# A change to a kernel

A Trainium2 kernel in raw Bass. Each change is traced through the code before it is run; then its result is given, and at the end why.

## The inputs

From the reference program:

~~~python
D_MODEL = 1024
BATCH = 1
SEQ = 512
DEPTH = 2
MLA_HEADS = 4
QK_NOPE_DIM = 128
QK_ROPE_DIM = 64
QK_HEAD_DIM = QK_NOPE_DIM + QK_ROPE_DIM
V_HEAD_DIM = 128
Q_LORA_RANK = 256
KV_LORA_RANK = 128
ROPE_THETA = 10000.0
SB_HEADS = 4
SB_HEAD_DIM = 128
D_FF = 2816
CONV_WIDTH = 3
BLOCK_Q = 128
SUB = 16
N_SUB = BLOCK_Q // SUB
EPS = 1e-6
N_MOD = 6
MLA_WIDTH = MLA_HEADS * V_HEAD_DIM
SB_WIDTH = SB_HEADS * SB_HEAD_DIM
IN_SPLITS = (Q_LORA_RANK, KV_LORA_RANK, QK_ROPE_DIM, SB_WIDTH, SB_WIDTH, SB_WIDTH, D_MODEL, D_MODEL)
D_IN = sum(IN_SPLITS)
IN_SPLIT_POINTS = [sum(IN_SPLITS[:i + 1]) for i in range(len(IN_SPLITS) - 1)]
CTX_LEN = 256
GRID_W = 64
N_MIXERS = 2
N_HEADS = 16
N_KV_HEADS = 4
HEAD_DIM = D_MODEL // N_HEADS
KV_GROUP = N_HEADS // N_KV_HEADS
ROPE_PAIRS_PER_AXIS = HEAD_DIM // 4
Q_BLOCK = 128
CONV_WIDTH_2 = 31
CONV_PAD = CONV_WIDTH_2 // 2
D_FF_2 = (((8 * D_MODEL + 2) // 3 + 255) // 256) * 256
N_CONV_LAYERS = (DEPTH + N_MIXERS - 1) // N_MIXERS
def setup_inputs(seed=0):
    out = dict(first_inputs(seed))
    for name, value in second_inputs(seed + 1).items():
        if name != "x":
            out[name + "_2"] = value
    return out
def setup_inputs(seed=0):
    import zlib
    import numpy as np
    out = dict(_drawn_inputs(seed))
    spreads = {}
    factors = {'g_norm1': 8.0,
     'b_in': 6.863,
     'g_q_lat': 8.0,
     'g_kv_lat': 8.0,
     'g_q_head': 8.0,
     'g_k_head': 8.0,
     'g_norm2': 6.708,
     'b_conv': 6.88,
     'conv_b_pw1_2': 64.0,
     'conv_b_dw_2': 200.0,
     'conv_ln_g_2': 23.632,
     'conv_ln_b_2': 64.0,
     'conv_b_pw2_2': 64.0,
     'attn_q_g_2': 64.0,
     'attn_k_g_2': 64.0,
     'ctx_2': 4.085,
     'c_ctx_2': 4.177,
     'b_mod_2': 8.0,
     'norm_g_2': 6.834,
     'conv_w_pw1_2': 2.775,
     'conv_w_dw_2': 2.767,
     'attn_wq_2': 2.731,
     'attn_wk_2': 2.722}
    for name, (base, spread) in spreads.items():
        noise = np.random.default_rng([zlib.crc32(name.encode()), seed]).standard_normal(out[name].shape)
        drawn = base * np.exp(spread * noise) if base else spread * noise
        out[name] = __import__('jax').numpy.asarray(drawn.astype(out[name].dtype))
    for name, factor in factors.items():
        out[name] = (out[name] * factor).astype(out[name].dtype)
    return out
~~~

## The kernel

This version passes the check below. Parts that the changes do not touch are left out, as marked.

~~~python
import math
import numpy as np
import concourse.bass as bass
from concourse import mybir
ALU = mybir.AluOpType
ACT = mybir.ActivationFunctionType
AX = mybir.AxisListType
F32 = mybir.dt.float32
F32R = mybir.dt.float32r
I32 = mybir.dt.int32
P = 128
EPS = 1e-6
# ... lines 13 to 18 left out
        self.at = {}
# ... lines 20 to 22 left out
        self.squares, self.square_free = [], {}
        self.h_reader, self.h_before = [None], {}
        self.tmp_slot = {}
    def mark(self, name, *event, by=1):
        self.raised[name] = self.raised.get(name, 0) + by
        assert (name, event) not in self.at, (name, event)
        self.at[name, event] = self.raised[name]
        return self.sems[name], by
    def ready(self, name, *event):
        if self.known is None:
            return self.sems[name], self.at.get((name, event), 1)
        return self.sems[name], self.known[name, event]
def constants(theta, rope_half, seq, grid_w, pairs):
    i = np.arange(P)
    cols, at = [], {}
    def put(name, a):
        at[name] = (sum(c.shape[1] for c in cols), a.shape[1])
# ... lines 40 to 55 left out
    pair = (i % 64) // 2
    where = np.where((pair < pairs)[:, None], (t // grid_w)[None, :], (t % grid_w)[None, :]).astype(np.float32)
# ... lines 58 to 60 left out
def write(nc, a, out, tally):
    mark, ready = tally.mark, tally.ready
    _, SEQ, D = a["x"].shape
    CTX = a["ctx_2"].shape[1]
    DEPTH = a["w_in"].shape[0]
    KD = D // P
# ... lines 67 to 75 left out
    TAPS = a["conv_w_dw_2"].shape[1]
    QUADS = 4
    PAD = TAPS // 2
    CUTS = np.cumsum([0, 256, 128, 64, 512, 512, 512, D, D]).tolist()
    C_QL, C_KV, C_KR, C_Q, C_K, C_V, C_GM, C_GS, _ = CUTS
# ... lines 81 to 92 left out
    def vector(name, src, n, dup=False):
        row = vec_at[name] = sum(r[1] for r in vec_rows)
# ... lines 95 to 121 left out
    VEC = sum(r[1] for r in vec_rows)
    VT = -(-VEC // P)
    vcols = sb("vcols", [VEC])
    def vec(name, i=0, n=1):
        c = vec_at[name] + i
        return vcols[:, c:c + n]
    def const(name, lo=0, n=None):
        c, w = CST[name]
        return cst[:, c + lo:c + (w if n is None else lo + n)]
    KB = 1024
    small = sb("small", [48])
    tap_cols = sb("tap_cols", [4, QUADS, KD])
# ... lines 134 to 137 left out
    hl_base = nc.sbuf_base
# ... lines 139 to 144 left out
    SQ = [sb(f"sq{i}", [SEQ]) for i in range(2)]
# ... lines 146 to 159 left out
    def at(name, kb, shape, dt=F32):
        size = int(np.prod(shape)) * 4
        assert kb * KB + size <= 80 * KB, name
        return nc.alloc_sbuf_tensor_at(name, [P, *shape], dt, offset=int(base + kb * KB))
# ... lines 164 to 198 left out
    SPAN = SEQ + PAD + CTX
    C_AT = SEQ + PAD
    PE_FIRST = TAPS - 4 * QUADS
    def pe_from(j):
        return PE_FIRST
    JT = [nc.alloc_sbuf_tensor_at(f"both_tmp{i}", [P, SPAN], F32, offset=int(kc_base + 3136 * i)) for i in range(TM)]
    TMP = {**{("one", i): x for i, x in enumerate(TB)}, **{("both", i): x for i, x in enumerate(JT)}}
    SL = [nc.alloc_sbuf_tensor_at(f"both_gate{i}", [P, BOTH], F32, offset=int(tmp_base + 4 * BOTH * i)) for i in range(2)]
# ... lines 207 to 213 stand in the diff
    YB = at("YB", 24, [KD, BOTH])
    vt_c = [at(f"vt_c{i}", 16 + i, [CTX]) for i in range(2)]
    KT = (SEQ + CTX) // P
    q_parts = at("q_parts", 0, [2 * KD, SEQ], F32R)
    k_hi, k_lo = at("k_hi", 32, [KVH, SEQ + CTX], F32R), at("k_lo", 44, [KVH, SEQ + CTX], F32R)
    v_parts = at("v_parts", 56, [KT, KVH, 3, HD], F32R)
    heads_in = [at(f"heads_in{i}", 74 + 2 * i, [SEQ]) for i in range(3)] + [spare]
    p2 = [nc.alloc_sbuf_tensor_at(f"p2{i}", [P, SEQ + CTX], F32, offset=int(hl_base + 8 * KB + 3 * KB * i)) for i in range(2)]
# ... lines 222 to 236 left out
    PS = nc.alloc_psum_tensor("PS", [P, 8, 512], F32)
# ... lines 238 to 240 left out
    for row, n, src, dup in vec_rows:
        while n:
# ... lines 243 to 250 left out
            row, n = row + k, n - k
    for n in (["bank_full%d" % b for b in range(8)] + ["bank_free%d" % b for b in range(8)]
              + ["raw_in%d" % r for r in range(RAW)]
              + ["w0_in%d" % i for i in range(KD)] + SIGNALS):
        tally.sems[n] = nc.alloc_semaphore(n)
    bank_of, use_of, uses = tally.banks, {}, {}
    holder, turn_of = {}, {"work": 0}
    slabs, split_no, release = [], {}, {}
    def full(job):
        return ready("bank_full%d" % bank_of[job], *job)
    def free(job):
        return tally.sems["bank_free%d" % bank_of[job]], use_of[job]
    def fill(job):
        return mark("bank_full%d" % bank_of[job], *job)
    def empty(job):
        return tally.sems["bank_free%d" % bank_of[job]], 1
    def bank(job, n=SEQ):
        if n > SEQ:
            return banks2(job, n)
        return PS[:, bank_of[job], 0:n]
# ... lines 271 to 294 left out
    WARM = 8
    def by_pool(key):
        return key[0] in BLOCK_1_SLABS or key[0:2] == ("dn", 1)
    def low_ready(key):
        return ready("w_low_pool" if by_pool(key) else "w_low", key)
    block_cm = nc.Block()
    block = block_cm.__enter__()
# ... lines 302 to 308 stand in the diff
            if ring in ("work", "pair"):
                size = 2 if ring == "pair" else 1
                b = turn_of["work"]
                b += b % size
                b %= 6
                turn_of["work"] = (b + size) % 6
            else:
                b, size = {"stat": 6, "mod": 7}[ring], 1
            begin_at(job, b, size)
# ... lines 318 to 338 left out
        def gemm(job, w, xh, xl, n, cols=slice(0, P), start=True, stop=True, each=None):
# ... lines 340 to 346 left out
        def linear(job, key, src, n):
# ... lines 348 to 350 left out
            gemm(job, w, Hh, Hl, n).then_inc(*fill(job))
            release[key] = full(job)
            mods()
        def both(job, w, i, cols, x, c, first, last, streams="xc"):
# ... lines 355 to 359 left out
        def linear_both(job, src, c_tag, kind="split"):
# ... lines 361 to 366 left out
            mm.then_inc(*fill(job))
            release[job] = full(job)
        def linear_pair_both(tag, *two):
# ... lines 370 to 377 left out
            for s, t in (("x", tag), ("c", c_tag)):
                for i in range(KD):
                    pe.wait_ge(*ready("h_low", t, i))
                    for (job, _, _), w in zip(two, ws):
                        mm = both(job, w, i, slice(0, P), (Hh[:, i, :], Hl[:, i, :]), (hc[0][:, i, :], hc[1][:, i, :]),
                                  i == 0, i == KD - 1, s)
                        if s == "c" and i == KD - 1:
                            mm.then_inc(*fill(job))
                            release[job] = full(job)
        def linear_pair(tag, n, *two):
# ... lines 388 to 393 left out
            for i in range(KD):
                pe.wait_ge(*ready("h_low", tag, i))
                for (job, _, _), w in zip(two, ws):
                    mm = three(bank(job, n), w[0][:, i, :], w[1][:, i, :], Hh[:, i, 0:n], Hl[:, i, 0:n],
                               i == 0, i == KD - 1)
                    if i == KD - 1:
                        mm.then_inc(*fill(job))
# ... lines 401 to 403 left out
        def stat(job, parts, n, matrix="ones"):
            for ev, lo, hi, first, final in parts:
                if first:
                    begin(job, "stat" if stream(job) == "x" else "mod")
                pe.wait_ge(*ready("squares", ev))
# ... lines 409 to 412 left out
                if final:
                    mm.then_inc(*fill(job))
                    tally.square_free[ev] = lambda: full(job)
                else:
                    mm.then_inc(*mark("squares_used", ev))
                    tally.square_free[ev] = lambda ev=ev: ready("squares_used", ev)
        def token_stat(job, part, n, first, final):
            for t in range(n // P):
# ... lines 421 to 431 stand in the diff
                                      const("ident"))
                mm.then_inc(*fill(job))
            keep_warm(fill_in[1])
        def summed_stat(tag, c, n):
            job, ev = ("ss", tag), (tag, c)
            if c > 0:
                i = len(tally.squares) % 2
                tally.squares.append(ev)
                tally.square_free[ev] = lambda: ready("sums", ev)
            if c == KD - 1:
                begin(job, "stat" if stream(job) == "x" else "mod")
                pe.wait_ge(*ready("sums", (tag, c - 1)))
                token_stat(job, STATS[stream(job)][0], n, True, False)
# ... lines 445 to 450 stand in the diff
            else:
                stat(("ss", tag), [((tag, c), 0, P, c == 0, c == KD - 1)], n)
            if c == KD - 1 and tag in WARM_AFTER:
                keep_warm(WARM_AFTER[tag])
        def norm_stats(tag, c):
# ... lines 456 to 462 stand in the diff
            if holder.get(b):
                pe.wait_ge(*free(holder[b]))
            holder[b] = None
            for _ in range(count):
                pe.matmul(PS[:, b, :], const("ident"), cst[:, 0:512], start=True, stop=True)
# ... lines 468 to 486 left out
        def mod_total(block_of):
# ... lines 488 to 494 left out
            mm.then_inc(*fill(job))
# ... lines 496 to 503 left out
        def mod_turn(block_of):
            job = ("mod_t", *block_of)
            begin(job)
            pe.wait_ge(*free(("mod", *block_of)))
            for q in range(4):
                mm = pe.transpose(bank(job)[:, q * P:(q + 1) * P], mod_row[:, q * P:(q + 1) * P], const("ident"))
            mm.then_inc(*fill(job))
        def mods():
            pace[0] += 1
            if queue and pace[0] % pace[1] == 0:
                what, block_of, r = queue.pop(0)
                if what == "rows":
                    pe.wait_ge(*ready("mod_w_in", block_of, r))
                    mm = mod_rows(block_of, r, mod_w)
                    if r == KD - 1:
                        mm.then_inc(*fill(("mod", *block_of)))
# ... lines 520 to 532 left out
        def load_x(s):
            n = NS[s]
            for c in range(KD):
# ... lines 536 to 541 left out
                mm.then_inc(*fill(job))
        def to_tokens(job, src):
# ... lines 544 to 546 left out
            mm.then_inc(*fill(job))
        def last_turns(j):
            tag = ("post", ("ffn", 1, "x"))
            job, ev = ("ss", tag), (tag, j)
# ... lines 551 to 560 left out
            if j == KD - 1:
                begin(job, "stat")
                pe.wait_ge(*ready("sums", (tag, j - 1)))
                pe.wait_ge(*ready("squares", ev))
# ... lines 565 to 568 left out
                mm.then_inc(*fill(job))
# ... lines 570 to 582 left out
        def ffn_both():
            tag, w2 = ("f", 0, "x"), a["ffn_w2_2"][0]
            for lo, hi in F_GROUPS:
# ... lines 586 to 592 left out
                for j in range(KD):
# ... lines 594 to 604 left out
                    mm.then_inc(*fill(job))
# ... lines 606 to 610 left out
        def down(name, w_src, half, n, stat_tag, after=None):
            for j in range(KD):
# ... lines 613 to 624 left out
                mm.then_inc(*fill(job))
# ... lines 626 to 631 left out
            if half == 1 and stat_tag:
                norm_stat(stat_tag, KD - 1, n)
                token_rows(stat_tag)
        def conv_both():
            for j in range(KD):
                w = {x: a["conv_w_pw1_2"][0, :, c0 + j * P:c0 + (j + 1) * P] for x, c0 in (("a", 0), ("g", D))}
                if j == 0:
                    linear_pair_both(("n", 0, "x"), *((("pw1" + x, "x", j), w[x], "split") for x in "ag"))
                else:
# ... lines 641 to 660 stand in the diff
                if j > 1:
                    linear_both(("pw2", "x", j), pw2(j), ("ln", "c"))
# ... lines 663 to 682 stand in the diff
        def attention_inputs():
            tag, c_tag = ("n", 1, "x"), ("n", 1, "c")
            wk = lambda p: a["attn_wk_2"][0, :, p * P:(p + 1) * P]
            linear_pair_both(tag, *((("k2", "x", p), wk(p), "split") for p in range(2)))
            jobs = attention_jobs
# ... lines 688 to 703 left out
        def head_stat(one):
# ... lines 705 to 709 left out
            pe.matmul(bank(job), const("swap_pair"), head_in(one)[:, :], start=True, stop=True).then_inc(*fill(job))
        def ctx_key_stat(g):
            stat(("ss", "k2", "c", g), [(("k2", "c", g), 0, P, True, True)], CTX, "blocks")
        def values_turned(job, n):
# ... lines 714 to 719 left out
            mm.then_inc(*fill(("turned", *job)))
# ... lines 721 to 731 left out
        def up_latents(l):
# ... lines 733 to 735 left out
            for h in range(HEADS):
# ... lines 737 to 739 left out
                three(bank(job), w[0][:, 0, c], w[1][:, 0, c], kv_h[:, :], kv_l[:, :], True, True).then_inc(*fill(job))
            wv = [x[:, 0, :].rearrange("p (h two c) -> p h two c", h=HEADS, two=2)[:, :, 1, :] for x in w]
            for t in range(QT):
# ... lines 743 to 747 left out
                pe.matmul(o, kv_h[:, tile], wv[1], start=False, stop=True, skip_group_check=True)\
                  .then_inc(*fill(job))
            release[key] = full(job)
            W = NOPE + ROPE
            for pair in range(2):
# ... lines 753 to 759 left out
                for h in range(2):
                    job = ("qn", l, 2 * pair + h)
                    begin(job)
                    gemm(job, w, ql_h, ql_l, SEQ, slice(h * P, (h + 1) * P)).then_inc(*fill(job))
                job = ("qr", l, pair)
                begin(job)
                gemm(job, w, ql_h, ql_l, SEQ, slice(2 * P, 3 * P)).then_inc(*fill(job))
                release[key] = full(job)
        def stick_scores(l, h):
            for job, kbs in zip([("z", l, h, i) for i in range(3)], ((0,), (1, 3), (2,))):
# ... lines 770 to 778 left out
                mm.then_inc(*fill(job))
# ... lines 780 to 1029 left out
    def first_slab(tag):
        return {"n1": ("kv", tag[1]), "n2": ("up", tag[1], 0, 0), "f": ("up1", *tag[1:], 0), "ln": ("pw2", tag[1], 0),
                "n": (("pw1a", "k2")[tag[1]] if tag[0] == "n" else "", tag[-1], 0)}[tag[0]]
# ... lines 1033 to 1043 left out
    def _(dve):
# ... lines 1045 to 1050 left out
        sr, newton = {"x": None, "c": None}, {"x": None, "c": None}
        tmp_free, tmp_n = {}, {"one": 0, "both": 0}
        def after(inst, name, *event):
            inst.then_inc(*mark(name, *event))
            return tally.sems[name], tally.at[name, event]
        def own(inst):
            chain_n[0] += 1
            return after(inst, "dve_chain", chain_n[0])
        def ahead(key):
            for k, i in slabs_ahead(key, done):
                mod_work(done[0])
                if by_pool(k):
                    continue
                src, high = halves(slab_of[k], raw[number[k] % RAW], Wh[i])
                _, low = halves(slab_of[k], raw[number[k] % RAW], Wl[i])
                dve.wait_ge(*ready("w_high", k))
                dve.tensor_tensor(low, src, high.bitcast(F32), ALU.subtract).then_inc(*mark("w_low", k))
# ... lines 1068 to 1106 left out
        def tmp(event, ring="one"):
# ... lines 1108 to 1113 left out
        def rstd(job, n, count):
            s = stream(job)
            tag, by_token = job[1], job[1] in BY_TOKEN
            v, y, t, r = (TOKENS if by_token else STATS)[s]
            n = n // P if by_token else n
            sums_over[job] = count, newton[s]
            dve.wait_ge(*ready("stat_ln", job))
            if newton[s]:
                dve.wait_ge(*newton[s])
            dve.tensor_scalar(v[:, 0:n], bank(job, n), 1.0 / count, EPS, ALU.mult, ALU.add).then_inc(*empty(job))
            dve.wait_ge(*free(job))
            dve.wait_ge(*ready("stat_y", job))
            done_ = own(dve.tensor_tensor(t[:, 0:n], y[:, 0:n], y[:, 0:n], ALU.mult))
            dve.wait_ge(*done_)
            done_ = own(dve.scalar_tensor_tensor(t[:, 0:n], v[:, 0:n], -0.5, t[:, 0:n], ALU.mult, ALU.mult))
            dve.wait_ge(*done_)
            if sr[s] and not by_token:
                dve.wait_ge(*sr[s])
            root_ = dve.scalar_tensor_tensor(r[:, 0:n], t[:, 0:n], 1.5, y[:, 0:n], ALU.add, ALU.mult)
            done_ = after(root_, "stat_r", tag) if by_token else own(root_)
            dve.wait_ge(*done_)
            newton[s] = done_
        def sum_squares(tag, c):
            if 0 < c < KD - 1:
                s, ev = stream(("ss", tag)), (tag, c)
# ... lines 1139 to 1144 left out
        def scaled(o, x, g, n, rows=slice(0, P), s="x", r=None):
            return dve.scalar_tensor_tensor(o, x, g, STATS[s][3][rows, 0:n] if r is None else r, ALU.mult, ALU.mult)
        def norm_to_h(tag, n, g, sh, gains=None, ring="one"):
# ... lines 1148 to 1161 left out
            for c in range(KD):
                slot[c], o = tmp(("h", tag, c), ring)
                one = scaled(o[:, 0:n], XS[s][:, c, 0:n], g(c), n, s=s, r=bank(("r", tag), n) if by_token else None)
                if by_token:
                    one.then_inc(*(empty(("r", tag)) if c == KD - 1 else mark("h_pre", tag, c)))
# ... lines 1167 to 1171 left out
        def norms_to_h(kind, l, ring="both"):
# ... lines 1173 to 1194 left out
        def post_norm(tag, n, src, gg, ring="one"):
            s = tag[-1]
            row, prev = ("r", ("post", tag)), None
            dve.wait_ge(*full(row))
            x = XS[s]
            def add(c, i, t):
# ... lines 1201 to 1203 left out
            for c in range(KD):
# ... lines 1205 to 1208 left out
                else:
                    t.then_inc(*empty(row))
# ... lines 1211 to 1220 left out
        def conv_both():
# ... lines 1222 to 1226 left out
            def gate(j):
# ... lines 1228 to 1232 left out
                if j >= 2:
                    dve.wait_ge(*ready("shifted", j - 2, 3, 3))
                dve.scalar_tensor_tensor(u[:, PAD:PAD + SEQ], bank(a_), b, SL[j % 2][:, 0:SEQ], ALU.add, ALU.mult)
                dve.scalar_tensor_tensor(u[:, C_AT + PAD:C_AT + PAD + CTX], bank(a_, BOTH)[:, SEQ:], b, SL[j % 2][:, SEQ:],
                                         ALU.add, ALU.mult).then_inc(*empty(a_))
                dve.wait_ge(*free(a_))
            def add_pe_taps(j, own_taps):
                dve.wait_ge(*own_taps)
                dve.wait_ge(*full(("taps", j)))
                dve.tensor_tensor(CV[:, j, :], CV[:, j, :], bank(("taps", j), SPAN), ALU.add).then_inc(*empty(("taps", j)))
            gate(0)
            for j in range(KD):
# ... lines 1245 to 1249 left out
                for tap in range(2, pe_from(j)):
                    if tap == 5 and j > 0:
                        add_pe_taps(j - 1, own_taps)
                    if tap in (4, 8) and j + 1 < KD:
                        ahead(("pw1a" if tap == 4 else "pw1g", "x", j + 1))
                    dve.wait_ge(*t[tap % 2])
                    t[tap % 2] = own(dve.scalar_tensor_tensor(accs[tap % 2], u[:, tap:tap + SPAN], vec("w_dw", tap * KD + j),
                                                              accs[tap % 2], ALU.mult, ALU.add))
                dve.wait_ge(*t[0])
                dve.wait_ge(*t[1])
# ... lines 1260 to 1267 stand in the diff
                for c in range(KD):
                    ins = dve.scalar_tensor_tensor(CV[:, c, where[s]], bank(job, n), -1.0 / D, CV[:, c, where[s]],
                                                   ALU.mult, ALU.add)
                    ins.then_inc(*(empty(job) if c == KD - 1 else mark("centred", s, c)))
# ... lines 1272 to 1282 stand in the diff
            for j in range(KD):
                ahead(("pw2", "x", j))
                for s in ("x", "c"):
                    sum_squares(("post", ("conv", s)), j - 1)
            post_norms(("conv",), 0, 8)
        def post_norms(tag, l, what):
            for s in ("x", "c"):
                rstd(("ss", ("post", (*tag, s))), NS[s], D)
# ... lines 1291 to 1293 left out
        def ffn_both():
            norms_to_h("f", 0)
            for lo, hi in F_GROUPS:
                for f in range(lo, hi):
# ... lines 1298 to 1303 left out
                    dve.tensor_tensor(o[:, 0:BOTH], SL[f % 2][:, :], bank(u3, BOTH), ALU.mult).then_inc(*empty(u3))
                    dve.wait_ge(*ready("g_high", "both", f))
                    low_of(gb_l[:, f - lo, :], gb_h[:, f - lo, :], i, BOTH, "g_low", "both", f)
                for j in range(KD):
# ... lines 1308 to 1313 left out
                    if lo > 0:
                        dve.wait_ge(*full(job))
                        dve.wait_ge(*free(("dn_both", 0, j)))
                        dve.tensor_tensor(YB[:, j, :], YB[:, j, :], bank(job, BOTH), ALU.add).then_inc(*empty(job))
            post_norms(("ffn", 0), 0, 9)
        def ffn_2(l, s):
# ... lines 1320 to 1322 left out
            for half in range(2):
                for f in range(half * FH, (half + 1) * FH):
# ... lines 1325 to 1330 left out
                    dve.tensor_tensor(o[:, 0:n], sl[f % 2][:, 0:n], bank(u3, n), ALU.mult).then_inc(*empty(u3))
                    dve.wait_ge(*ready("g_high", *name, f))
                    low_of(g_l[:, f % FH, 0:n], g_h[:, f % FH, 0:n], i, n, "g_low", *name, f)
                for j in range(KD):
# ... lines 1335 to 1337 left out
                    if half == 1:
# ... lines 1339 to 1341 left out
                        dve.tensor_tensor(Y[:, j, 0:n], Y[:, j, 0:n], bank(job, n), ALU.add).then_inc(*empty(job))
# ... lines 1343 to 1345 left out
        def y_to_tokens(j):
            job = ("yt", j)
            dve.wait_ge(*full(job))
            dve.tensor_copy(YT[:, :, j * P:(j + 1) * P], bank(job).rearrange("p (t c) -> p t c", c=P)).then_inc(*empty(job))
        def last_norm():
# ... lines 1351 to 1354 left out
            dve.tensor_scalar(v, PS[:, bank_of[job], 0:QT], 1.0 / D, EPS, ALU.mult, ALU.add).then_inc(*empty(job))
# ... lines 1356 to 1369 left out
        def copy_tokens(job, n):
# ... lines 1371 to 1373 left out
            dve.tensor_copy(dst[:, :, c * P:(c + 1) * P], bank(job, n).rearrange("p (t c) -> p t c", c=P))\
               .then_inc(*empty(job))
        def rope(job, buf, n):
            dve.wait_ge(*full(job))
            i, o = tmp(("rope", job))
            dve.tensor_tensor(o[:, 0:n], bank(job, n), turnS[:, 0:n], ALU.mult).then_inc(*empty(job))
# ... lines 1380 to 1434 left out
        def vec_columns(tiles):
            for v0 in range(tiles[0], tiles[-1] + 1, 4):
                job = ("vec", v0)
                lo, hi = v0 * P, min(v0 + 4, tiles[-1] + 1) * P
                hi = min(hi, VEC)
# ... lines 1440 to 1503 left out
        for l in range(DEPTH):
# ... lines 1505 to 1641 left out
            for half in range(2):
                for f in range(half * FH, (half + 1) * FH):
                    ups = [("up", l, s, f) for s in range(2)]
                    tok = [None, None]
                    for tap in (1, 0):
                        for s in range(2):
# ... lines 1648 to 1652 left out
                            lag = 2 - tap
# ... lines 1654 to 1685 left out
        for n in range(len(tiles) + 10):
# ... lines 1687 to 1704 left out
            if 0 <= n - 5 < len(tiles):
# ... lines 1706 to 1710 left out
                if n % 2 == 0:
                    dve.wait_ge(*ready("pt2_high", "ctx", u))
                    dve.tensor_tensor(pt2_lo[u % 2][:, QT:, :], bank(("pt2_ctx", u)).rearrange("p (k c) -> p k c", k=KT - QT),
                                      pt2_hi[u % 2][:, QT:, :].bitcast(F32), ALU.subtract).then_inc(*empty(("pt2_ctx", u)))
# ... lines 1715 to 1726 left out
    def _(act):
# ... lines 1728 to 1731 left out
        def own(inst):
            chain_n[0] += 1
            inst.then_inc(*mark("act_chain", chain_n[0]))
            return tally.sems["act_chain"], chain_n[0]
        def ahead(key):
            for k, i in slabs_ahead(key, done):
                n = number[k]
                src, high = halves(slab_of[k], raw[n % RAW], Wh[i])
                act.wait_ge(*ready("raw_in%d" % (n % RAW), k))
                if done[0] >= WS:
                    act.wait_ge(*release[keys[done[0] - WS]])
                act.activation(high, src, ACT.Copy).then_inc(*mark("w_high", k))
        table_set = [None]
        def ln_and_exp():
            if table_set[0] != LN_AND_EXP:
                act.preload_act_table_set(LN_AND_EXP)
                table_set[0] = LN_AND_EXP
        def silu(o, src, **kw):
            table_set[0] = None
            return act.activation(o, src, ACT.Silu, **kw)
        def evict(job, o, n, func=ACT.Copy, bias=None, scale=1.0):
# ... lines 1753 to 1756 left out
            act.activation(o, bank(job, n), func, scale=scale, **kw).then_inc(*empty(job))
        def square(event, src, n, rows=slice(0, P), bias=0.0):
            if event[1] == KD - 2 and ("ss", event[0]) in sums_over:
                ln_and_exp()
            if event[0] in SUMMED and event[1] == 0:
# ... lines 1762 to 1764 left out
                act.activation(STATS[stream(job)][0][:, 0:n], src, ACT.Square, bias=bias).then_inc(*mark("squares", event))
# ... lines 1766 to 1768 left out
            if i >= 2:
                act.wait_ge(*tally.square_free[tally.squares[i - 2]]())
            act.activation(SQ[i % 2][rows, 0:n], src, ACT.Square, bias=bias).then_inc(*mark("squares", event))
# ... lines 1772 to 1790 left out
        def norm_to_h(tag, n, sh, between=None):
# ... lines 1792 to 1794 left out
            if tally.h_before.get(tag):
                act.wait_ge(*full(tally.h_before[tag]))
            if between:
                between()
            for c in range(KD):
                act.wait_ge(*(free(("r", tag)) if tag in BY_TOKEN and c == KD - 1 else ready("h_pre", tag, c)))
# ... lines 1801 to 1811 left out
        def conv_both():
            norms_to_h("n", 0, lambda c: free(("x_t", "c", c)))
            for j in range(KD):
                ahead(("pw1a", "x", j))
                ahead(("pw1g", "x", j))
# ... lines 1817 to 1834 stand in the diff
            for j in range(KD):
                job = ("pw2", "x", j)
                ahead(job)
                act.wait_ge(*full(job))
                for x, lo, hi in (("x", 0, SEQ), ("c", SEQ, BOTH)):
                    square((("post", ("conv", x)), j), bank(job, BOTH)[:, lo:hi], hi - lo, bias=vec("b_pw2", j))
                evict(job, YB[:, j, :], BOTH, ACT.Identity, vec("b_pw2", j))
# ... lines 1842 to 1846 left out
        def ffn_both():
            norms_to_h("f", 0, lambda c: ready("x_new", ("conv", "c"), c))
            for lo, hi in F_GROUPS:
                for f in range(lo, hi):
# ... lines 1851 to 1857 left out
                    if f == lo and lo > 0:
                        act.wait_ge(*full(("dn_both", F_GROUPS[F_GROUPS.index((lo, hi)) - 1][0], KD - 1)))
# ... lines 1860 to 1873 left out
        def ffn_2(l, s):
# ... lines 1875 to 1905 left out
            act.activation(y, PS[:, bank_of[job], 0:QT], ACT.Ln, scale=1.0 / D, bias=const("eps")).then_inc(*mark("stat_ln", job))
# ... lines 1907 to 2176 left out
    def _(pool):
        for i, (o, src) in enumerate(pieces[1]):
            pool.dma_start(o, src).then_inc(*mark("vec_in_rest", *([i] if i + 1 < len(pieces[1]) else []), by=16))
# ... lines 2180 to 2188 left out
        for g in range(4):
            for i in range(4):
                one = pool.tensor_copy(tap_cols[32 * i:32 * i + 32, g, :, :],
                                       w_dw[32 * g:32 * g + 32, PE_FIRST + i:PE_FIRST + i + 4 * QUADS - 3:4, :])
                one.then_inc(*mark("tap_cols", g, i))
                pool.wait_ge(*ready("tap_cols", g, i))
        pool.wait_ge(*full(("dn", 1, DEPTH - 1, "x", 1, KD - 1)))
        for j in range(KD):
            if j >= 2:
                pool.wait_ge(*full(("taps", j - 2)))
            w = tap_cols[:, :, :, j].rearrange("p g q -> p q g").unsqueeze(3).broadcast_to([P, QUADS, 4, 32])
            fold = const("fold").unsqueeze(1).unsqueeze(1).broadcast_to([P, QUADS, 4, 32])
            pool.tensor_tensor(WQ[j % 2][:, :, :, :], fold, w, ALU.mult).then_inc(*mark("tap_weights", j))
        def own(inst, *event):
            inst.then_inc(*mark("ctx_parts", *event))
            return ready("ctx_parts", *event)
        pool.wait_ge(*ready("x_new", ("ffn", 0, "x"), KD - 1))
# ... lines 2206 to 2229 left out
    def _(sp):
        def load_x(s):
            for t in range(NS[s] // P):
                last = t == NS[s] // P - 1
                sp.dma_start(xin[s][:, t, :], (a["x"] if s == "x" else a["ctx_2"])[0, t * P:(t + 1) * P, :])\
                  .then_inc(*mark("x_in", s, *([] if last else [t]), by=16))
        cv_in = lambda o, v: (o, v.rearrange("(p t) -> p t", t=KD))
        sp.dma_start(cst[:, :], cst_dram[:, :]).then_inc(*mark("const_in", by=16))
        loads = [cv_in(cvec[2][:, 0, :], a["c_2"][0]), cv_in(cvec[2][:, 1, :], a["c_ctx_2"]),
                 cv_in(cvec[1][:, 0, :], a["c"][0])]
        for i, (o, src) in enumerate(loads):
            sp.dma_start(o, src).then_inc(*mark("c_in", *([] if i == 2 else [i]), by=16))
        sp.dma_start(pos_i[:, :], a["positions"][0:1, :].broadcast_to([P, SEQ])).then_inc(*mark("pos_in", by=16))
        load_x("x")
        def load_slab(n, src, k, w, key):
            o = raw[n % RAW][:, 0:k * w].rearrange("p (k c) -> p k c", k=k)
            for lo, hi, piece in src:
                last = [] if hi == w else [lo]
                sp.dma_start(o[:, :, lo:hi], piece).then_inc(*mark("raw_in%d" % (n % RAW), key, *last, by=16))
        for r in range(KD):
            if r == KD - 1:
                for n, (key, src, k, w, _) in enumerate(slabs[0:2]):
                    load_slab(n, src, k, w, key)
            sp.dma_start(w0[r][:, :], a["w_ada"][0, :, 0:FIRST].rearrange("(p t) c -> p t c", t=KD)[:, r, :])\
# ... lines 2254 to 2267 stand in the diff
            while mod_units and n >= (before[2] + 5 if before else 4):
                block_of, r, _ = unit = mod_units.pop(0)
                if before:
                    if summed_mod(before[0]):
                        sp.wait_ge(*ready("mod_sum", *before[0:2]))
                    elif before[1] == KD - 1:
                        sp.wait_ge(*full(("mod", *before[0])))
                    else:
                        sp.wait_ge(*ready("mod_w_used", *before[0:2]))
# ... lines 2277 to 2279 left out
                sp.dma_start(mod_w[:, :], w_mod.rearrange("(p t) c -> p t c", t=KD)[:, r, :])\
                  .then_inc(*mark("mod_w_in", block_of, r, by=16))
            if key == ("up", DEPTH - 1, 1, 3):
                sp.wait_ge(*full(("wo", DEPTH - 1, KD - 1)))
                load_x("c")
            if key == ("up", DEPTH - 1, 0, 0):
                sp.wait_ge(*ready("rotated", ("swap", "q", DEPTH - 1, 1)))
                sp.dma_start(turnC[:, :], turn_dram[:, 0:SEQ]).then_inc(*mark("turn_in", 0, by=16))
                sp.dma_start(turnS[:, :], turn_dram[:, SEQ:2 * SEQ]).then_inc(*mark("turn_in", by=16))
# ... lines 2289 to 2291 left out
            if n >= RAW:
                sp.wait_ge(*low_ready(slabs[n - RAW][0]))
            if n >= 2:
                load_slab(n, src, k, w, key)
        for t in range(QT):
            sp.wait_ge(*ready("out_rows", t))
            sp.dma_start(out[0, t * P:(t + 1) * P, :], XT[:, t, :]).then_inc(*mark("stored", t, by=16))
        sp.wait_ge(*ready("stored", QT - 1))
    block_cm.__exit__(None, None, None)
# ... lines 2301 to 2307 stand in the diff
NAMES = ("x c positions w_ada b_ada g_norm1 w_in b_in g_q_lat w_uq g_kv_lat w_ukv g_q_head g_k_head w_branch_mla "
         "w_branch_sb w_out g_norm2 w_up w_conv b_conv w_down c_2 ctx_2 c_ctx_2 w_mod_2 b_mod_2 norm_g_2 "
         "conv_w_pw1_2 conv_b_pw1_2 conv_w_dw_2 conv_b_dw_2 conv_ln_g_2 conv_ln_b_2 conv_w_pw2_2 conv_b_pw2_2 "
         "attn_wq_2 attn_wk_2 attn_wv_2 attn_wo_2 attn_q_g_2 attn_k_g_2 ffn_w1_2 ffn_w3_2 ffn_w2_2").split()
def kernel(**inputs):
# ... lines 2313 to 2316 left out
    for _ in range(2):
# ... lines 2318 to 2321 left out
        tally = Tally(known)
# ... lines 2323 to 2326 left out
~~~

## The check

Each version is built for the chip and then run in the instruction-level simulator with its race detector on. The run must end, and the outputs must be finite and agree with the reference within bounds. A version can fail by a data race, a semaphore race, a deadlock, NaN or inf, wrong values, a read of memory that it has not written, or a refusal by the build. The simulator fills memory that was never written with NaN and refuses most reads of bytes that still belong to an earlier tile.

## Change 1, to the kernel above

~~~diff
--- before.py
+++ after.py
@@ -207,7 +207,7 @@
     U = [at(f"U{i}", 3.25 * i, [SPAN + 2 * PAD]) for i in range(2)]
     CV = at("CV", 6.5, [KD, SPAN])
     UQ_W = SPAN + 4 * (QUADS - 1)
-    UQ = at("UQ", 31, [4, UQ_W])
+    UQ = [at("UQ", 31, [4, UQ_W]), nc.alloc_sbuf_tensor_at("UQ_last", [P, 4, UQ_W], F32, offset=int(hl_base - 16 * KB))]
     WQ = [at(f"WQ{i}", 44 + 3 * i, [QUADS, 4, 32]) for i in range(2)]
     F_GROUPS = [(max(0, hi - 4), hi) for hi in range(FC - 4 * (FC // 4), FC + 1, 4) if hi > 0]
     gb_h, gb_l = at("gb_h", 0, [4, BOTH], F32R), at("gb_l", 12, [4, BOTH], F32R)
@@ -302,7 +302,7 @@
     NS = {"x": SEQ, "c": CTX}
     SUMMED = ([("n2", l) for l in range(DEPTH)] + [("n1", 1), ("n", 0, "x"), ("post", ("att", "x")), ("post", ("ffn", 1, "x"))]
               + [("post", (*y, x)) for y in (("conv",), ("ffn", 0)) for x in "xc"])
-    BY_TOKEN = [t for t in SUMMED if t != ("post", ("ffn", 1, "x"))]
+    BY_TOKEN = [t for t in SUMMED if t != ("post", ("ffn", 1, "x"))] + [("ln", s) for s in "xc"]
     @block.tensor
     def _(pe):
         def begin(job, ring="work"):
@@ -421,11 +421,12 @@
                 mm = pe.matmul(PS[:, bank_of[job], t:t + 1], part[:, t * P:(t + 1) * P], const("ones", 0, 1),
                                start=first and t == 0, stop=final, skip_group_check=True)
             return mm
-        def token_rows(*tags, fill_in=(1, 2)):
-            keep_warm(fill_in[0])
+        def token_rows(*tags, fill_in=(1, 2), rings=None):
+            if fill_in[0]:
+                keep_warm(fill_in[0])
             for tag in tags:
                 job, s = ("r", tag), stream(("ss", tag))
-                begin(job)
+                begin(job, rings[s] if rings else "work")
                 pe.wait_ge(*ready("stat_r", tag))
                 for t in range(NS[s] // P):
                     mm = pe.transpose(bank(job)[:, t * P:(t + 1) * P], TOKENS[s][3][:, t:t + 1].broadcast_to([P, P]),
@@ -445,6 +446,20 @@
                 pe.wait_ge(*ready("squares", ev))
                 token_stat(job, SQ[i], n, False, True).then_inc(*fill(job))
                 tally.square_free[ev] = lambda: full(job)
+        def chunk_stat(tag, c, n):
+            job, ev = ("ss", tag), (tag, c)
+            if c == 0:
+                begin(job)
+            i = len(tally.squares) % 2
+            tally.squares.append(ev)
+            pe.wait_ge(*ready("squares", ev))
+            mm = token_stat(job, SQ[i], n, c == 0, c == KD - 1)
+            if c == KD - 1:
+                mm.then_inc(*fill(job))
+                tally.square_free[ev] = lambda: full(job)
+            else:
+                mm.then_inc(*mark("squares_used", ev))
+                tally.square_free[ev] = lambda: ready("squares_used", ev)
         def norm_stat(tag, c, n):
             if tag in SUMMED:
                 summed_stat(tag, c, n)
@@ -456,7 +471,7 @@
             for s in ("x", "c"):
                 one = (tag[0], (*tag[1][:-1], s)) if tag[0] == "post" else (*tag[:-1], s)
                 norm_stat(one, c, NS[s])
-        WARM_AFTER = {("n1", 0): WARM, ("ln", "c"): 4, ("f", 0, "c"): 4, ("n", 1, "c"): 4, ("f", 1, "x"): WARM}
+        WARM_AFTER = {("n1", 0): WARM, ("f", 0, "c"): 4, ("n", 1, "c"): 4, ("f", 1, "x"): WARM}
         def keep_warm(count=WARM):
             b = turn_of["work"]
             turn_of["work"] = (b + 1) % 6
@@ -641,20 +656,27 @@
                     for x in "ag":
                         linear_both(("pw1" + x, "x", j), w[x], ("n", 0, "c"))
                     quad_taps(j - 1)
-            for c in range(KD):
-                if c == KD - 1:
-                    quad_taps(c)
-                for s, ring in (("x", "stat"), ("c", "mod")):
+            def mean_of(s, chunks):
+                n, job = NS[s], ("mean", s)
+                at_s = slice(0, SEQ) if s == "x" else slice(C_AT, SPAN)
+                for c in chunks:
                     if c == 0:
-                        begin(("mean", s), ring)
-                    pe.wait_ge(*free(("taps", c)))
-                    at_s = slice(0, SEQ) if s == "x" else slice(C_AT, SPAN)
-                    mm = pe.matmul(bank(("mean", s), NS[s]), const("ones"), CV[:, c, at_s], start=c == 0, stop=c == KD - 1,
+                        begin(job, "stat" if s == "x" else "mod")
+                    pe.wait_ge(*(ready("last_taps") if (s, c) == ("x", KD - 1) else free(("taps", c))))
+                    mm = pe.matmul(bank(job, n), const("ones"), CV[:, c, at_s], start=c == 0, stop=c == KD - 1,
                                    skip_group_check=True)
                     if c == KD - 1:
-                        mm.then_inc(*fill(("mean", s)))
+                        mm.then_inc(*fill(job))
+            mean_of("x", range(KD - 1))
+            quad_taps(KD - 1, "x")
+            mean_of("c", range(4))
+            quad_taps(KD - 1, "c")
+            mean_of("x", [KD - 1])
+            mean_of("c", range(4, KD))
             for s in ("x", "c"):
-                pre(("ln", s), NS[s])
+                for c in range(KD):
+                    chunk_stat(("ln", s), c, NS[s])
+            token_rows(("ln", "x"), ("ln", "c"), fill_in=(0, 4), rings={"x": "stat", "c": "mod"})
             pw2 = lambda j: a["conv_w_pw2_2"][0, :, j * P:(j + 1) * P]
             linear_pair_both(("ln", "x"), *((("pw2", "x", j), pw2(j), "split") for j in range(2)))
             for j in range(1, KD):
@@ -663,20 +685,23 @@
                 norm_stats(("post", ("conv", "x")), j - 1)
             norm_stats(("post", ("conv", "x")), KD - 1)
             token_rows(*(("post", ("conv", s)) for s in "xc"), fill_in=(1, 4))
-        def quad_taps(j):
-            job = ("taps", j)
-            begin(job, "pair")
-            pe.wait_ge(*ready("shifted", j, 3, 3))
-            pe.wait_ge(*ready("tap_weights", j))
+        def quad_taps(j, streams="xc"):
+            job, taps = ("taps", j), UQ[j // (KD - 1)]
+            if "x" in streams:
+                begin(job, "pair")
+                pe.wait_ge(*ready("tap_weights", j))
+            pe.wait_ge(*ready("shifted" if "c" in streams else "shifted_x", j, 3, 3))
             b, first = bank_of[job], (pe_from(j) - PE_FIRST) // 4
-            for at_s, o in ((slice(0, SEQ), PS[:, b, :]), (slice(C_AT, SPAN), PS[:, b + 1, PAD:PAD + CTX])):
+            for x, at_s, o in (("x", slice(0, SEQ), PS[:, b, :]), ("c", slice(C_AT, SPAN), PS[:, b + 1, PAD:PAD + CTX])):
+                if x not in streams:
+                    continue
                 for q in range(first, QUADS):
                     lag = 4 * (q - first)
                     for g in range(4):
                         mm = pe.matmul(o[32 * g:32 * g + 32, :], WQ[j % 2][:, q, g, :],
-                                       UQ[:, g, at_s.start + lag:at_s.stop + lag], start=q == first, stop=q == QUADS - 1,
+                                       taps[:, g, at_s.start + lag:at_s.stop + lag], start=q == first, stop=q == QUADS - 1,
                                        skip_group_check=True)
-            mm.then_inc(*fill(job))
+            mm.then_inc(*(fill(job) if "c" in streams else mark("taps_x")))
         def pre(tag, n):
             for c in range(KD):
                 norm_stat(tag, c, n)
@@ -1260,8 +1285,15 @@
                 own_taps = tmp_free[i] = own(dve.tensor_tensor(accs[0], accs[0], accs[1], ALU.add))
                 if j + 1 < KD:
                     gate(j + 1)
-            add_pe_taps(KD - 1, own_taps)
             where = {"x": slice(0, SEQ), "c": slice(C_AT, SPAN)}
+            last_taps = ("taps", KD - 1)
+            dve.wait_ge(*own_taps)
+            dve.wait_ge(*ready("taps_x"))
+            dve.tensor_tensor(CV[:, KD - 1, where["x"]], CV[:, KD - 1, where["x"]], bank(last_taps), ALU.add)\
+               .then_inc(*mark("last_taps"))
+            dve.wait_ge(*full(last_taps))
+            dve.tensor_tensor(CV[:, KD - 1, where["c"]], CV[:, KD - 1, where["c"]],
+                              PS[:, bank_of[last_taps] + 1, PAD:PAD + CTX], ALU.add).then_inc(*empty(last_taps))
             for s in ("x", "c"):
                 job, n = ("mean", s), NS[s]
                 dve.wait_ge(*full(job))
@@ -1272,11 +1304,17 @@
             for s in ("x", "c"):
                 tag, n, slot = ("ln", s), NS[s], {}
                 high, lo = h_of(tag)
-                rstd(("ss", tag), n, D)
+                row = ("r", tag)
+                if s == "x":
+                    rstd(("ss", tag), n, D)
+                dve.wait_ge(*full(row))
                 for c in range(KD + 1):
                     if c < KD:
                         slot[c], o = tmp((tag, c), "both")
-                        sr[s] = after(scaled(o[:, 0:n], CV[:, c, where[s]], vec("ln_g", c), n, s=s), "ln_pre", tag, c)
+                        scaled(o[:, 0:n], CV[:, c, where[s]], vec("ln_g", c), n, s=s, r=bank(row, n))\
+                            .then_inc(*(empty(row) if c == KD - 1 else mark("ln_pre", tag, c)))
+                    if s == "x" and c == 1:
+                        rstd(("ss", ("ln", "c")), CTX, D)
                     if c > 0:
                         dve.wait_ge(*ready("h_high", tag, c - 1))
                         low_of(lo[:, c - 1, 0:n], high[:, c - 1, 0:n], slot[c - 1], n, "h_low", tag, c - 1)
@@ -1817,18 +1855,19 @@
                 if j >= 2:
                     act.wait_ge(*free(("pw1a", "x", j - 2)))
                 evict(("pw1g", "x", j), SL[j % 2][:, :], BOTH, ACT.Sigmoid, vec("b_pw1", KD + j))
+            ahead(first_slab(("ln", "x")))
+            ln_and_exp()
             where = {"x": slice(0, SEQ), "c": slice(C_AT, SPAN)}
             for s in ("x", "c"):
                 for c in range(KD):
                     act.wait_ge(*(free(("mean", s)) if c == KD - 1 else ready("centred", s, c)))
                     square((("ln", s), c), CV[:, c, where[s]], NS[s])
-            for s in ("x", "c"):
                 root(("ss", ("ln", s)), NS[s])
-            ahead(first_slab(("ln", "x")))
             act.wait_ge(*full(tally.h_before["ln", "x"]) if tally.h_before.get(("ln", "x")) else full(("pw1g", "x", KD - 1)))
+            act.wait_ge(*own(silu(small[:, 24:25], const("eps"))))
             for s in ("x", "c"):
                 for c in range(KD):
-                    act.wait_ge(*ready("ln_pre", ("ln", s), c))
+                    act.wait_ge(*(free(("r", ("ln", s))) if c == KD - 1 else ready("ln_pre", ("ln", s), c)))
                     o = tb((("ln", s), c))[:, 0:NS[s]]
                     act.wait_ge(*own(silu(o, o, bias=vec("ln_b", c))))
                     act.activation(h_of(("ln", s))[0][:, c, :], o, ACT.Copy).then_inc(*mark("h_high", ("ln", s), c))
@@ -2254,14 +2293,22 @@
               .then_inc(*mark("w0_in%d" % r, by=16))
         def shifted_copies(j):
             sp.wait_ge(*free(("pw1a", "x", j)))
-            if j >= 1:
+            if j == KD - 1:
+                sp.wait_ge(*full(("pw1g", "x", j)))
+            elif j >= 1:
                 sp.wait_ge(*full(("taps", j - 1)))
             w = SPAN + TAPS - 4 - pe_from(j)
+            if j < KD - 1:
+                copies(j, "shifted", 0, w)
+            else:
+                copies(j, "shifted_x", 0, C_AT)
+                copies(j, "shifted", C_AT, w)
+        def copies(j, signal, lo, hi):
             for g in range(4):
                 for i in range(4):
-                    sp.dma_start(UQ[32 * i:32 * i + 32, g, 0:w],
-                                 U[j % 2][32 * g:32 * g + 32, pe_from(j) + i:pe_from(j) + i + w])\
-                      .then_inc(*mark("shifted", j, g, i, by=16))
+                    sp.dma_start(UQ[j // (KD - 1)][32 * i:32 * i + 32, g, lo:hi],
+                                 U[j % 2][32 * g:32 * g + 32, pe_from(j) + i + lo:pe_from(j) + i + hi])\
+                      .then_inc(*mark(signal, j, g, i, by=16))
         number = {s[0]: i for i, s in enumerate(slabs)}
         before = None
         for n, (key, src, k, w, kind) in enumerate(slabs):
@@ -2301,7 +2348,7 @@
 BLOCK_1_SLABS = set("kv kr ql q ukv uq k v gm gs bm bs wo up".split())
 SIGNALS = """const_in vec_in vec_in_rest mod_w_in mod_w_used mod_sum c_in pos_in x_in turn_in c_act angle sines
 w_high w_low w_low_pool w_used squares squares_used sums stat_ln stat_y h_pre h_high h_low x_new
-shifted tap_weights tap_cols centred ln_pre stat_r
+shifted shifted_x taps_x last_taps tap_weights tap_cols centred ln_pre stat_r
 g_high g_low hidden gate conv_last rotated kr_scaled qr_scaled kv_scaled kv_high kv_low ql_scaled ql_high
 ql_low minus_abs log_part log_terms stick_w ysb_high neg_max p_scaled pt_used ym_high merged merged_high
 merged_low head_scaled high_parts low_parts ctx_parts v_high pt2_high neg_max2 p2_scaled sum_inverse pt2_used query_gain y2_high y2_other y2_low y_gained out_rows stored dve_chain act_chain""".split()
~~~

### Trace

1. The diff in order.
   - `UQ` becomes a list; the second entry, `UQ_last`, sits at `hl_base - 16 * KB`.
   - `BY_TOKEN` gains `("ln","x")` and `("ln","c")`.
   - `token_rows` takes `rings`; `chunk_stat` is new and uses a work bank, `SQ`, `squares` and `squares_used`.
   - `WARM_AFTER` loses `("ln","c")`.
   - The means are reordered around a split last `quad_taps`.
   - `quad_taps` takes `streams` and picks `UQ[j // (KD - 1)]`.
   - DVE adds the last taps in two halves (`taps_x`, `last_taps`), then scales from a PSUM row.
   - ACT moves `ahead`, `ln_and_exp` and `root`, and adds a Silu on `small[:, 24:25]`.
   - SP splits the last shifted copies over `shifted_x` and `shifted`, and changes the wait before them.
   - `SIGNALS` gains `shifted_x`, `taps_x` and `last_taps`.

2. Sizes. KD = 8, SEQ = 512, CTX = 256, TAPS = 31, PAD = 15, so SPAN = 783, C_AT = 527, PE_FIRST = 15 and UQ_W = 795. `UQ_last` takes 4 * 795 * 4 = 12720 bytes, inside 16384. For j = 0..6, `j // 7` is 0; for j = 7 it is 1. In the split, x copies columns 0..526 and c copies 527..794 (w = 783 + 31 - 4 - 15 = 795). PE's x matmuls read up to 512 + 12 = 524, and its c matmuls read 527 up to 795. Every column read belongs to the copy its signal covers.

3. What lies under `UQ_last`? The allocation before `hl_base` is left out. The wait `sp.wait_ge(*full(("pw1g", "x", j)))` suits `Hh` ([8, 512] fp32 is 16 KiB), whose last reader before the `h_high` for `ln` is that job. The next printed writer is ACT's `h_high` for `ln`. It waits on `ln_pre`, which DVE issues after `dve.wait_ge(*full(last_taps))`, hence after the matmuls reading `UQ_last`. If the owner is `Hh`, the reuse is ordered both ways; the owner itself is not printed.

4. Did the removed SP wait protect only the buffer? Before, each j >= 1 waited on `full(("taps", j - 1))`. Besides keeping `UQ` from being overwritten, it proved that all sixteen DMAs of j - 1 had landed, because PE waits on `ready("shifted", j - 1, 3, 3)` before those taps. One set adds 16 * 16 = 256 to `shifted`. Set 0 ends at 256, set 5 at 1536, set 6 at 1792 and set 7 at 2048.

5. Middle trip, j = 3: SP waits for `full(("taps", 2))`, so `shifted` stands at 768 with nothing outstanding, and only set 3 can take it to 1024. The count is unambiguous.

6. Last trip, j = 7: SP waits on `free(("pw1a","x",7))` and `full(("pw1g","x",7))`. It then issues sixteen DMAs on `shifted_x` and sixteen on `shifted`. PE's wait for set 6 is `shifted >= 1792`. Does either SP wait imply that set 6 landed?
   - `full(pw1g 7)`: PE's loop at j = 7 runs `linear_both` for pw1a and pw1g, and only afterwards `quad_taps(6)`. The fill therefore precedes PE's wait on set 6.
   - Its banks: pw1a, pw1g and taps take three pairs of the six work banks in turn. pw1g 7 thus needs an earlier job freed, and taps 6 is not yet issued.
   - `free(pw1a 7)`: this is raised by DVE `gate(7)`, which waits `ready("shifted", 5, 3, 3)`, that is 1536 only. It runs at the end of iteration 6. Iteration 6 adds `taps 5` at tap 5; `add_pe_taps(6)` comes in iteration 7, after `gate(7)`.

   Neither wait covers set 6.

7. Could another SP wait between the two calls cover it? The call site is left out. The printed wait there is `low_ready(slabs[n - RAW][0])`. DVE's `ahead` calls run at taps 4 and 8 only while `j + 1 < KD`, so none printed runs in iteration 7 after `add_pe_taps(6)`. The mod waits concern mod jobs, with no printed tie to taps 6. No printed line closes the gap.

8. Does queue order help? The Trainium skill's DMA page says that completion is not FIFO per issuing engine, and that two DMAs in flight sharing one semaphore can let a wait pass on the later one's early increments. Set 7's `shifted` increments can therefore stand in for missing ones of set 6, so `shifted >= 1792` can be met while part of `UQ[0]` is stale. The `shifted_x` signal separates the halves of set 7 from each other, not set 7 from set 6. In time, set 6 has most of a DVE iteration to land, so values would likely be right; the ordering is nevertheless missing.

9. The last taps in PSUM. `quad_taps(7,"x")` writes bank b and marks `taps_x`; DVE reads bank b while PE writes bank b + 1 for c. The banks differ, so there is no collision. The c half waits on `full(last_taps)`, and `empty` comes once. `mean_of("x", [KD - 1])` waits on `last_taps`, which DVE raises after `taps_x`; no cycle forms.

10. The statistics. `chunk_stat` begins in the work ring, since bank 6 still holds the mean. The rows then go to banks 6 and 7 after the means are freed by the last centring. PE transposes x's row, then waits on `stat_r` of c. DVE raises that in the x loop at c == 1, having needed only x's row. ACT's `root` for c precedes its `ln_pre` waits and follows squares that DVE has already centred. This chain advances.

11. The scaling. `scaled(..., r=bank(row, n))` takes one PSUM tensor input and one SBUF tensor, which is legal. The last chunk raises `empty(row)`, and ACT and its wait both use `free(("r", ("ln", s)))` for c == 7. The Silu writes `small[:, 24:25]`; other users of that column are not printed.

12. Weighing. The fault met first is the wait on `shifted` for set 6, which increments of set 7 can meet because `full(("taps", 6))` no longer stands before them. It follows from the printed waits under any timing that a happens-before detector considers. A data race on `UQ[0]` is its consequence and ranks behind it. The unseen owner under `UQ_last` and an unseen SP wait leave some doubt. The forecast is a semaphore race.

Verdict before the run: it fails with a semaphore race (chance of passing: 22 in 100).

### Result

The version failed with a semaphore race.

~~~text
SemaphoreRace: SP (I-28143) increments semaphore 153:shifted from 1792 to 1808 and is not ordered after PE (I-8818)'s wait for it >= 1792, which can be met by SP (I-28105) (incremented it to 1552), SP (I-28106) (incremented it to 1568), SP (I-28107) (incremented it to 1584), SP (I-28108) (incremented it to 1600), SP (I-28109) (incremented it to 1616), SP (I-28110) (incremented it to 1632), SP (I-28111) (incremented it to 1648), SP (I-28112) (incremented it to 1664), SP (I-28113) (incremented it to 1680), SP (I-28114) (incremented it to 1696), SP (I-28115) (incremented it to 1712), SP (I-28116) (incremented it to 1728), SP (I-28117) (incremented it to 1744), SP (I-28118) (incremented it to 1760), SP (I-28119) (incremented it to 1776), SP (I-28120) (incremented it to 1792) and also by SP (I-28106) (incremented it to 1568), SP (I-28107) (incremented it to 1584), SP (I-28108) (incremented it
~~~

## Trying a fix

Steps 4, 6 and 8 found it. PE's wait for `shifted` at 1792 belongs to set 6; SP's increment from 1792 to 1808 is set 7's first. The replaced `full(("taps", j - 1))` ordered them. Waiting for set 6's completion restores order without waiting for its matmuls.

~~~diff
--- before.py
+++ after.py
@@ -2303,4 +2303,5 @@
             else:
                 copies(j, "shifted_x", 0, C_AT)
+                sp.wait_ge(*ready("shifted", KD - 2, 3, 3))
                 copies(j, "shifted", C_AT, w)
         def copies(j, signal, lo, hi):
~~~

SP now waits for 1792 before any increment of set 7, so those increments follow all that PE counted. Set 6 is already issued and needs nothing later, so no cycle forms. The second buffer, split halves and early x copies stay, and no semaphore or space is added. The remaining risk is a hidden second fault, such as the unprinted owner under `UQ_last` or of `small[:, 24:25]`. Chance of passing: 80 in 100.

The patched version passed the check.

The pass confirms that SP's wait for set 6 closes the race in the simulator; the patched version was not run on a chip. It cures the fault: `shifted` holds all of set 6 before set 7 adds to it. It gives up the overlap of set 7's c copies, and of what SP issues after them, with set 6. The forecast's "before any increment of set 7" is too wide: the sixteen x copies raise `shifted_x` ahead of that wait.

## Why change 1 failed

The deciding rule is for a wait for at least a count: an increment that it did not count is safe when ordered after the wait, or after the increments that it counted. The parent kernel met the first condition through `full(("taps", 6))`. The Trainium skill's DMA page describes the same hazard for DMAs in flight sharing a semaphore, with stale reads seen on trn2, so a chip could read stale `UQ[0]` bytes.

The trace in hindsight. The forecast of a semaphore race was right. Step 6 decided it by testing both remaining SP waits, and step 8 gave the mechanism. Step 7 rested on the left-out call site of `shifted_copies`; the result settles that no wait there orders the pair. Step 3 guessed `Hh` under `UQ_last`, and step 11 left `small[:, 24:25]` open; the patched version's pass shows no fault from either in the simulator. Step 8's remark that values would likely be right was not tested. The data race on `UQ[0]` named in step 12 is absent from the patched version, where PE's wait needs all of set 6.

To carry over. When a change gives a DMA set its own buffer and drops the wait that guarded reuse, check whether that wait also kept the set's increments on a shared cumulative semaphore behind the consumer's wait for the previous set, or behind the increments that this wait counts. Either order is enough; the patch supplies the second.
